# A change to a kernel

A Trainium2 kernel in raw Bass. Each change is traced through the code before it is run; then its result is given, and at the end why.

## The inputs

From the reference program:

~~~python
D_MODEL = 1024
BATCH = 1
SEQ = 512
DEPTH = 1
DEC_BATCH = 8
DEC_SEQ = 4
PAST_LEN = 4096
PAGE_SIZE = 128
RET_HEADS = 4
RET_QK_DIM = D_MODEL // 8
RET_V_DIM = D_MODEL // 4
RET_CHUNK = 128
RET_THETA = 10000.0
RET_QK = RET_HEADS * RET_QK_DIM
RET_V = RET_HEADS * RET_V_DIM
ATT_GROUPS = ((128, 1), (512, 4), (2048, 16))
N_GROUPS = 3
ATT_HEADS = 4
ATT_HEAD_DIM = 64
ROPE_DIM = ATT_HEAD_DIM // 4
ROPE_THETA = 500000.0
BAND_BLOCK = 128
ATT_W = N_GROUPS * ATT_HEADS * ATT_HEAD_DIM
ATT_OUT = ATT_HEADS * ATT_HEAD_DIM
D_FF = 2816
CONV_W = 3
EPS = 1e-6
IN_WIDTHS = (RET_QK, RET_QK, RET_V, RET_V, ATT_W, ATT_W, ATT_W, D_MODEL, D_MODEL)
D_IN = 2 * RET_QK + 2 * RET_V + 3 * ATT_W + 2 * D_MODEL
kernel_name = 'hybrid_retention_dilated_attn_convffn_step'
F32 = jnp.float32
_drawn_inputs = setup_inputs
def setup_inputs(seed: int = 0) -> dict:
    key = jax.random.key(seed)
    ks = jax.random.split(key, 24)
    nrm = jax.random.normal
    L = DEPTH
    def gain(k):
        return 1.0 + 0.02 * nrm(k, (L, D_MODEL), F32)
    def win_len(w):
        return min(w, PAST_LEN)
    return {
        'x_prompt': nrm(ks[0], (BATCH, SEQ, D_MODEL), F32),
        'x_sample': nrm(ks[1], (DEC_BATCH, DEC_SEQ, D_MODEL), F32),
        'cache_kv_g0': nrm(ks[2], (L, DEC_BATCH, win_len(ATT_GROUPS[0][0]), 2, ATT_HEADS, ATT_HEAD_DIM), F32),
        'cache_kv_g1': nrm(ks[3], (L, DEC_BATCH, win_len(ATT_GROUPS[1][0]), 2, ATT_HEADS, ATT_HEAD_DIM), F32),
        'cache_kv_g2': nrm(ks[4], (L, DEC_BATCH, win_len(ATT_GROUPS[2][0]), 2, ATT_HEADS, ATT_HEAD_DIM), F32),
        'state_ret': 0.5 * nrm(ks[5], (L, DEC_BATCH, RET_HEADS, RET_QK_DIM, RET_V_DIM), F32),
        'state_conv': nrm(ks[6], (L, DEC_BATCH, CONV_W - 1, 2 * D_FF), F32),
        'norm_mix_pre': gain(ks[7]),
        'w_in': nrm(ks[8], (L, D_MODEL, D_IN), F32) * D_MODEL ** -0.5,
        'w_branch_ret': nrm(ks[9], (L, RET_V, D_MODEL), F32) * RET_V ** -0.5,
        'w_branch_attn': nrm(ks[10], (L, ATT_OUT, D_MODEL), F32) * ATT_OUT ** -0.5,
        'w_out': nrm(ks[11], (L, D_MODEL, D_MODEL), F32) * D_MODEL ** -0.5,
        'norm_mix_post': gain(ks[12]),
        'norm_ffn_pre': gain(ks[13]),
        'w_ffn_up': nrm(ks[14], (L, D_MODEL, 2 * D_FF), F32) * D_MODEL ** -0.5,
        'conv_w': nrm(ks[15], (L, CONV_W, 2 * D_FF), F32) * CONV_W ** -0.5,
        'conv_b': 0.02 * nrm(ks[16], (L, 2 * D_FF), F32),
        'w_ffn_down': nrm(ks[17], (L, D_FF, D_MODEL), F32) * D_FF ** -0.5,
        'norm_ffn_post': gain(ks[18]),
    }
def setup_inputs(seed=0):
    import zlib
    import numpy as np
    out = dict(_drawn_inputs(seed))
    spreads = {}
    factors = {'norm_mix_post': 3.51, 'norm_ffn_pre': 2.754, 'conv_b': 3.427, 'norm_ffn_post': 5.004}
    for name, (base, spread) in spreads.items():
        noise = np.random.default_rng([zlib.crc32(name.encode()), seed]).standard_normal(out[name].shape)
        drawn = base * np.exp(spread * noise) if base else spread * noise
        out[name] = __import__('jax').numpy.asarray(drawn.astype(out[name].dtype))
    for name, factor in factors.items():
        out[name] = (out[name] * factor).astype(out[name].dtype)
    return out
~~~

## The kernel

This version passes the check below. Parts that the changes do not touch are left out, as marked.

~~~python
import itertools
import math
from contextlib import ExitStack
import numpy as np
import concourse.bass as bass
from concourse import mybir
D = 1024
KT = D // 128
SEQ = 512
NB = 8
DT = 4
TS = NB * DT
NTOK = SEQ + TS
HALF = NTOK // 2
TILES = 5
PAST = 4096
RH, DK, DV, CHUNK = 4, 128, 256, 128
# ... lines 18 to 20 left out
FT = DFF // 128
# ... lines 22 to 24 left out
S_RET, S_ATT, S_RG, S_GB, S_GA, S_BA = 0, 16, 34, 42, 58, 66
S_OUT = S_BA + 2
S_UP = S_OUT + 8
S_DN = S_UP + 2 * FT
NSLOT = S_DN + FT
BA_W = 256
BLOCKS = ([(S_RET + 4 * n, 4, 2, 512) for n in range(4)] + [(S_ATT + 4 * n, 4, 2, 512) for n in range(4)]
          + [(S_ATT + 16, 2, 4, 256)] + [(S_RG + 4 * n, 4, 2, 512) for n in range(2)]
          + [(S_OUT + 4 * n, 4, 2, 512) for n in range(2)] + [(S_DN + 11 * n, 11, 2, 512) for n in range(2)])
# ... lines 34 to 39 stand in the diff
def rows(i):
    return 128 if i < 4 else TS
def cols(i):
    return slice(128 * i, 128 * i + rows(i))
def band_blocks(qb):
    return range(max(qb - 1, 0), qb + 1)
# ... lines 46 to 54 left out
def psum_uses():
    order = []
    for i in range(TILES):
        for half in range(2):
            order.append((("x", i, half), 5 + (2 * i + half) % 3))
    turned = lambda b: [(("t", b, i), 5 + i % 3) for i in range(TILES)]
    order += turned(BLK_RQ) + turned(BLK_RK)
    for c in range(4):
        order.append((("S", c), 5))
        if c == 0:
            order.append((("Ss",), 6))
# ... lines 66 to 72 left out
    for n in range(1, 9):
        order += [(("pt", n - 1, e), 6 + e) for e in range(2)]
        if n < 8:
            order += [(("s", n, e), 4 + e) for e in range(2)]
            order.append((("o", n - 1), 4))
    order += [(("st",), 4), (("sn",), 5), (("o", 7), 4), (("sp",), 6), (("spn",), 4), (("sv",), 7), (("so",), 5)]
    order += [(("ba", n, half), 5 + (2 * n + half) % 3) for n in range(KT) for half in range(2)]
    order.append((("os",), 5))
    for p, i in enumerate(NORM_ORDER):
        for half in range(2):
            order.append((("h2", i, half), 5 + (2 * p + half) % 3))
    order += [(("cv", j), 5 + j % 3) for j in range(2 * FT // 4)]
    seen, out = {}, {}
    for key, bank in order:
# ... lines 87 to 91 left out
SPLIT_NO = {k: n for n, k in enumerate(SPLIT_KEYS)}
# ... lines 93 to 159 left out
def build_layer(nc, a, o):
    F, R = mybir.dt.float32, mybir.dt.float32r
# ... lines 162 to 166 left out
    T1h = sb("T1h", 0, [128, KT, NTOK], R)
    T1l = sb("T1l", 4352, [128, KT, NTOK], R)
    T1s = sb("T1s", 8704, [128, KT, TS])
# ... lines 170 to 184 left out
    ss_n, rt_n, rs_n = (col(90 + 15 * k, 15) for k in range(3))
# ... lines 186 to 188 left out
    X = (STAT + 144 + 7) // 8 * 8
# ... lines 190 to 262 left out
    xo = sb("xo", X, [128, TILES, D])
# ... lines 264 to 286 left out
    fo = sb("fo", 0, [128, TILES, D])
    gfin = sb("gfin", 5120, [128, D])
# ... lines 289 to 300 left out
    P = [ctx.enter_context(nc.psum_tensor(f"bank{n}", [128, 512], F)) for n in range(8)]
    def sem(name):
        return ctx.enter_context(nc.semaphore(name))
    w_raw = [sem(f"w_raw{n}") for n in range(2)]
    w_hi, w_lo, w_used, w_seen = sem("w_hi"), sem("w_lo"), sem("w_used"), sem("w_seen")
    b_full = sem("b_full")
# ... lines 307 to 315 left out
    g2_in, gfin_in, cvs_in = sem("g2_in"), sem("gfin_in"), sem("cvs_in")
    act_step, dve_step, pool_step = sem("act_step"), sem("dve_step"), sem("pool_step")
# ... lines 318 to 337 left out
    s_max, s_exp, o_row, os_hi, os_lo = (sem(n) for n in ("s_max", "s_exp", "o_row", "os_hi", "os_lo"))
    branch_done = sem("branch_done")
    mix_sum, mix_hi, mix_lo = sem("mix_sum"), sem("mix_hi"), sem("mix_lo")
    n_sq, n_rt, x2_ready, h_ready = sem("n_sq"), sem("n_rt"), sem("x2_ready"), sem("h_ready")
    u_evac = [sem(f"u_evac{n}") for n in range(2)]
    conv_done, tail_done, head_ready, conv_tap = sem("conv_done"), sem("tail_done"), sem("head_ready"), sem("conv_tap")
# ... lines 344 to 350 stand in the diff
        bank, n = USES[key]
        eng.wait_ge(bank_free[bank], n + 1)
    def filled(eng, key):
        bank, n = USES[key]
        eng.wait_ge(bank_full[bank], n + 1)
        return P[bank]
# ... lines 357 to 372 left out
    def _(sp):
        def load_x(i):
            sp.dma_start(xin[0:rows(i), i, :], a["x_prompt"][0, 128 * i:128 * i + 128, :] if i < 4 else
                         a["x_sample"].rearrange("b t d -> (b t) d")).then_inc(x_in[i], 16)
        load_x(0)
        sp.dma_start(gpre[:], a["norm_mix_pre"].broadcast_to([128, D])).then_inc(gpre_in, 16)
        sp.dma_start(ca_t[:, 0:128], a["tables"][:, 0:128]).then_inc(ident_in, 16)
        load_x(1)
        sp.dma_start(wraw[:, 0, :], w_dram[0]).then_inc(w_raw[0], 16)
# ... lines 382 to 384 left out
        sp.dma_start(wraw[:, 1, :], w_dram[1]).then_inc(w_raw[1], 16)
        sp.dma_start(ca_t[:, 128:CA_N], a["tables"][:, 128:CA_N]).then_inc(ca_in, 16)
        sp.dma_start(cr_t[:], a["tables_ret"]).then_inc(cr_in, 16)
        sp.dma_start(convp[:], a["conv_params"]).then_inc(convp_in, 16)
        def load(slot):
            for j in range(2):
                sp.wait_ge(w_lo, slot + (j - 1))
                sp.wait_ge(w_seen, slot + (j - 1))
                src = w_dram[bass.ds(slot + j, 1)].rearrange("a p n -> p (a n)")
                sp.dma_start(wraw[:, j, :], src).then_inc(w_raw[j], 16)
        def move(g, b, piece, pieces):
# ... lines 396 to 399 left out
            sp.dma_start(cut(o[f"s_kv_g{g}"], 0), cut(kv_dram[g], DT * 512)).then_inc(windows_moved, 16)
        def load_beside_moves(first, b0):
            with sp.Fori(0, NB // 2) as it:
# ... lines 403 to 412 left out
        with sp.Fori(0, (S_UP + 2 - 42) // 2) as it:
            load(it * 2 + 42)
        load_beside_moves(S_UP + 2, NB // 2)
        with sp.Fori(0, (NSLOT - S_UP - 42) // 2) as it:
            load(it * 2 + (S_UP + 42))
        sp.wait_ge(k_out, 16 * (NG + 2))
        sp.wait_ge(av_out, 16 * (NG + 1))
        for g in range(NG):
            W = GROUPS[g][0]
            for which in range(2):
                sp.dma_start(o[f"s_kv_g{g}"][0, :, W - DT:W, which].rearrange("b t h d -> b t (h d)"),
# ... lines 424 to 435 stand in the diff
        def step(ins):
            steps[0] += 1
            ins.then_inc(pool_step, 1)
            pool.wait_ge(pool_step, steps[0])
        nc.gpsimd.memset(ss_r[:], 1.0).then_inc(cleared, 1)
        nc.gpsimd.memset(eps[:], EPS).then_inc(cleared, 1)
        nc.gpsimd.memset(vs[:], 0.0).then_inc(cleared, 1)
        nc.gpsimd.memset(qm[:], 0.0).then_inc(cleared, 1)
        for j in range(2):
            pool.wait_ge(w_hi, j + 1)
            nc.gpsimd.tensor_tensor(wlo[:, j, :], wraw[:, j, :], whi[:, j, :].bitcast(F), ALU.subtract).then_inc(w_lo, 1)
# ... lines 447 to 453 left out
        def store_prompt(which, g, prompt, signal):
            order = "(p n) h d -> p n (h d)" if which and g else "(n p) h d -> p n (h d)"
            dst = o[f"p_kv_g{g}"][0, 0, :, which].rearrange(order, p=128)
            pool.dma_start(dst, prompt[:, 4 - min(GROUPS[g][0], SEQ) // 128:4]).then_inc(signal, 16)
        pool.wait_ge(w_used, 2)
# ... lines 459 to 463 left out
        for c in range(4):
            if c:
                filled(pool, ("U", c - 1, 1))
            nc.gpsimd.tensor_tensor(kd[:].rearrange("p (h d) -> p h d", h=RH),
                                    RBk[:, c, :].rearrange("p (h d) -> p h d", h=RH),
                                    crv("kdec").unsqueeze(2).broadcast_to([128, RH, 128]), ALU.mult
# ... lines 470 to 472 left out
            step(nc.gpsimd.tensor_tensor(ks[0:TS], RBk[0:TS, 4, 128 * c:128 * c + 128],
                                         crv("kdecs")[0:TS, c:c + 1].broadcast_to([TS, 128]), ALU.mult))
            nc.gpsimd.tensor_copy(ks3[0:TS], ks[0:TS])
            step(nc.gpsimd.tensor_copy(ks3[TS:2 * TS], ks[0:TS]))
            step(nc.gpsimd.tensor_tensor(ks3[2 * TS:3 * TS], ks[0:TS], ks3[0:TS].bitcast(F), ALU.subtract))
            nc.gpsimd.tensor_tensor(km[0:3 * TS], ks3[0:3 * TS].bitcast(F).unsqueeze(1).broadcast_to([3 * TS, NB, 128]),
                                    crv("kown")[0:3 * TS].unsqueeze(2).broadcast_to([3 * TS, NB, 128]), ALU.mult
# ... lines 480 to 525 left out
        step(nc.gpsimd.memset(qbd[:], 0.0))
        for g in range(NG):
            for hp in range(2):
                for par in range(2):
                    dst = qbd[64 * par:64 * par + 64, g, hp, :].rearrange("p (n h) -> p n h", h=4)[:, :, 2 * hp + par]
                    last = nc.gpsimd.tensor_copy(dst, aqT[64 * par:64 * par + 64, 2 * g + hp, SEQ:NTOK])
        last.then_inc(qbd_ready, 1)
        pool.wait_ge(av_out, 16 * (NG + 1))
        pool.wait_ge(w_used, S_GA)
# ... lines 535 to 556 left out
        for i in range(TILES):
            r = rows(i)
# ... lines 559 to 562 left out
        pool.wait_ge(w_used, S_UP)
# ... lines 564 to 566 left out
        step(nc.gpsimd.memset(ub[:, :, :, 0:2], 0.0))
# ... lines 568 to 578 left out
                    nc.gpsimd.tensor_copy(cvt[:, bass.ds(tile * 18, 2)], ub[:, q, j, SEQ:SEQ + 2])
                    nc.gpsimd.tensor_copy(cvt[:, bass.ds(tile * 18 + 2, 16)].rearrange("p (b t) -> p b t", t=2),
                                          u_s[:, :, 4:6]).then_inc(tail_done, 1)
        for j in range(2 * FT // 4):
            emptied(pool, ("cv", j))
            pool.dma_start(o["p_conv"][0, 0, :, 512 * j:512 * j + 512], cvrow[0:2, j % 2, :]).then_inc(cv_out[j % 2], 16)
# ... lines 585 to 595 stand in the diff
        for n in range(2):
            pool.wait_ge(cv_out[n], 32 * (6 - n))
    @block.scalar
    def _(act):
        steps = [0]
        def step(ins):
            steps[0] += 1
            ins.then_inc(act_step, 1)
            act.wait_ge(act_step, steps[0])
        def w_split(s):
            act.wait_ge(w_raw[s % 2], 16 * (s // 2 + 1))
            if S_OUT <= s <= S_OUT + 4:
                act.wait_ge(w_used, S_BA)
            elif s in (S_OUT + 5, S_UP):
                act.wait_ge(w_used, S_BA + (1 if s == S_UP else 2))
            elif s in (S_OUT + 6, S_OUT + 7):
                act.wait_ge(mix_sum, KT)
            elif s >= 2:
                act.wait_ge(w_used, s - 1)
            nc.scalar.activation(w_halves(s)[0], wraw[:, s % 2, :], ACT.Copy).then_inc(w_hi, 1)
        def split_evac(key, Th, Ts, k0, i):
            b = filled(act, key)
            n = rows(i)
            src = b[:, 0:4 * n].rearrange("p (k n) -> p k n", k=4)
            c = cols(i) if key[0] != "h2" else HEAD_COLS[i]
            ins = nc.scalar.activation(Th[:, k0:k0 + 4, c], src, ACT.Copy)
            if i == 4 and Ts is not None:
                ins = nc.scalar.activation(Ts[:, k0:k0 + 4, :], src, ACT.Copy)
            ins.then_inc(split_hi, 1)
        def tile_end(bi, i):
            if i == 3:
                act.wait_ge(w_used, sum(BLOCKS[bi][:2]))
            else:
                act.wait_ge(b_full, 4 * bi + (2, 3, 4, 0, 1)[i])
        def sample_rows(b, width, dst, scales):
            quarter = width // 4
            ends, at_ = [], 0
            for w, scale in scales:
                at_ += w
                ends.append((at_, scale))
            for j in range(4):
                scale = next(s for end, s in ends if quarter * (j + 1) <= end)
                ins = nc.scalar.activation(dst[:, quarter * j:quarter * j + quarter], b[32 * j:32 * j + TS, 0:quarter],
                                           ACT.Copy, scale=scale)
            return ins
        def evac_block(bi, dst, sample_dst, scales):
            tile_end(bi, 4)
            sample_rows(P[4], BLOCKS[bi][3], sample_dst, scales).then_inc(b_free[4], 1)
            for i in range(4):
                tile_end(bi, i)
                at_ = 0
                for w, scale in scales:
                    ins = nc.scalar.activation(dst(i)[:, at_:at_ + w], P[i][:, at_:at_ + w], ACT.Copy, scale=scale)
                    at_ += w
                ins.then_inc(b_free[i], 1)
        def turn_evac(bi):
            for i in range(TILES):
                b = filled(act, ("t", bi, i))
                n = rows(i)
                src = b[:, 0:4 * n].rearrange("p (k n) -> p k n", k=4)
                if bi == BLK_RQ:
                    parts = ((qT, 0, 0, 4),)
                elif bi == BLK_RK:
                    parts = ((kT, 0, 0, 4),)
                elif bi == BLK_AQ:
                    parts = ((aqT, 0, 0, 4),)
                elif bi == BLK_AQK:
                    parts = ((aqT, 4, 0, 2), (akT, 0, 2, 2))
                else:
                    parts = ((akT, 2, 0, 4),)
                for dst, d0, s0, k in parts:
                    to, of = dst[:, d0:d0 + k, cols(i)], src[:, s0:s0 + k, :]
                    if dst is aqT and i < 4:
# ... lines 669 to 672 left out
        def half_squares(first_bi, x, junk_, base):
            for i in range(TILES):
                r = rows(i)
                if base + i:
                    act.wait_ge(half_sq, base + i)
                act.wait_ge(b_free[i], first_bi + 1)
                nc.scalar.activation(junk_[0:r, 0:512], x[0:r, i, 0:512], ACT.Square, accum_out=ss_h[0:r, i:i + 1]
                                     ).then_inc(half_sq, 1)
            act.wait_ge(half_sq, base + TILES)
# ... lines 682 to 688 stand in the diff
                    src = P[i][:, :]
                else:
                    act.wait_ge(b_free[4], bi + 1)
# ... lines 692 to 703 stand in the diff
                nc.scalar.activation(junk[0:r], xin[0:r, i, :], ACT.Square, accum_out=ss_x[0:r, i:i + 1]).then_inc(x_sq, 1)
# ... lines 705 to 715 stand in the diff
            BLK_RV: (lambda i: vt[:, i, 0:512], ((512, 1.0),)),
            BLK_RV + 1: (lambda i: vt[:, i, 512:1024], ((512, 1.0),)),
            BLK_AQ: (lambda i: RBq[:, i, :], ((512, HD ** -0.5),)),
            BLK_AQK: (lambda i: RBq[:, i, :], ((256, HD ** -0.5), (256, 1.0))),
            BLK_AK: (lambda i: RBq[:, i, :], ((512, 1.0),)),
# ... lines 721 to 755 left out
        for bi in range(BLK_RG):
            first, n = BLOCKS[bi][:2]
            for s in range(n - 1):
                w_split(first + s + 2)
# ... lines 760 to 776 left out
            dst, scales = dests[bi]
            evac_block(bi, dst, sample_dst[bi], scales)
            w_split(first + n + 1)
# ... lines 780 to 784 left out
        for g in range(2):
            bi = BLK_RG + g
            first, n = BLOCKS[bi][:2]
            for s in range(n - 1):
                w_split(first + s + 2)
# ... lines 790 to 795 left out
            sample_rows(P[4], 512, tmp_s[0:TS, :], ((512, 1.0),)).then_inc(b_free[4], 1)
            for j in range(TILES):
                if j == 0:
                    act.wait_ge(b_free[4], bi + 1)
                    dst, src = etmp[0:TS, 0, :], tmp_s[0:TS, :]
                else:
                    tile_end(bi, j - 1)
                    dst, src = etmp[:, j % 2, :], P[j - 1][:, :]
                if j >= 2:
                    act.wait_ge(r_ready, 5 * g + j - 1)
                nc.scalar.activation(dst, src, ACT.Tanh, scale=0.5).then_inc(e_ready, 1)
# ... lines 807 to 830 left out
        for s in range(16):
# ... lines 832 to 842 left out
            if s % 2 == 0:
                act.wait_ge(w_used, S_GB + s + 1)
# ... lines 845 to 847 left out
                nc.scalar.activation(gexp[:, HALF:NTOK], P[1][:, 0:HALF], ACT.Tanh, scale=0.5).then_inc(a_free[0], 1)
# ... lines 849 to 851 left out
        def sample_turned():
# ... lines 853 to 857 left out
            for g in range(2):
                src = b[:, 128 * (g + 1):128 * (g + 2)].rearrange("p (q j h) -> p q j h", q=4, j=8)
                dst = pad1[:, g, :].rearrange("p (q r) -> p q r", q=4)
# ... lines 861 to 873 left out
        for n in range(KT):
# ... lines 875 to 879 left out
            act.wait_ge(w_used, S_GA + n + 1)
            p = n % 2
            nc.scalar.activation(sga[:, n, 0:HALF], P[2 * p][:, 0:HALF], ACT.Tanh, scale=0.5)
            nc.scalar.activation(sga[:, n, HALF:NTOK], P[2 * p + 1][:, 0:HALF], ACT.Tanh, scale=0.5).then_inc(a_free[p], 1)
# ... lines 884 to 895 left out
        def out_evac(i):
            tile_end(BLK_OUT, i)
            nc.scalar.activation(xo[:, i, 0:512], P[i][:, :], ACT.Copy).then_inc(b_free[i], 1)
        def half_square(i):
            r = rows(i)
            act.wait_ge(b_free[i], BLK_OUT + 1)
            nc.scalar.activation(njunk[0:r, 0:512], xo[0:r, i, 0:512], ACT.Square, accum_out=ss_h[0:r, i:i + 1]
                                 ).then_inc(half_sq, 1)
        w_split(S_OUT + 4)
        tile_end(BLK_OUT, 4)
        sample_rows(P[4], 512, xo[0:TS, 4, 0:512], ((512, 1.0),)).then_inc(b_free[4], 1)
# ... lines 907 to 913 left out
        act.wait_ge(half_sq, 1)
        half_square(0)
        w_split(S_OUT + 7)
        for i in (1, 2, 3):
            act.wait_ge(half_sq, i + 1)
            half_square(i)
        act.wait_ge(half_sq, TILES)
# ... lines 921 to 924 left out
        def mixed_root(p):
# ... lines 926 to 930 left out
            else:
                b = filled(act, ("os",))
                sample_rows(b, 512, xo[0:TS, 4, 512:1024], ((512, 1.0),)).then_inc(b_free[4], 1)
# ... lines 934 to 941 left out
        def hidden_root(p):
# ... lines 943 to 945 left out
            nc.scalar.activation(njunk[0:r], xo[0:r, i, :], ACT.Square, accum_out=ss_n[0:r, 5 + i:6 + i]).then_inc(n_sq, 1)
# ... lines 947 to 968 left out
        def columns(at, n, j):
            q, t1 = n % 2, 2 * n + j + 1
            act.wait_ge(w_used, at * 2 + (S_UP + t1))
# ... lines 972 to 976 left out
            nc.scalar.activation(ub[:, q, j, 258:2 + SEQ], P[2 * j + 1][:, 0:256], ACT.Copy).then_inc(u_evac[j], 1)
# ... lines 978 to 1008 left out
        first, n = BLOCKS[BLK_DN][:2]
        for s in range(2 * n):
            if s == n - 1:
                evac_block(BLK_DN, lambda i: fo[:, i, 0:512], fo[0:TS, 4, 0:512], ((512, 1.0),))
            if s == n:
                half_squares(BLK_DN, fo, fjunk, TILES)
            if s == 2 * n - 1:
                tile_end(BLK_DN + 1, 4)
                sample_rows(P[4], 512, fo[0:TS, 4, 512:1024], ((512, 1.0),)).then_inc(b_free[4], 1)
            if first + s + 2 < NSLOT:
                w_split(first + s + 2)
        roots(BLK_DN + 1, fo, fjunk, 10, y_sq, y_rt)
    @block.tensor
    def _(pe):
        mm = nc.tensor.matmul
        def open_bank(key):
# ... lines 1025 to 1027 left out
            return P[bank], bank_full[bank]
        def turn(key, srcs, n, m=128):
            b, full = open_bank(key)
            for k, src in enumerate(srcs):
                last = nc.tensor.transpose(b[0:m, k * n:(k + 1) * n], src, ident[0:n, 0:n])
            last.then_inc(full, 1)
        def b_block(bi, Th, Tl, Ts, between=None, ready=None, operand=None, tail=1, ahead=0):
            first, n, per, w = BLOCKS[bi]
            quarter = w // 4
            def part(i, k, slot, kk):
                st, sp_ = k == 0, k == n * per - 1
                if k == 0:
                    if ready:
                        ready(i)
                    if bi:
                        pe.wait_ge(b_free[i], bi)
                Wh, Wl = whi[:, slot % 2, kk * w:(kk + 1) * w], wlo[:, slot % 2, kk * w:(kk + 1) * w]
                xh, xl = Th(k, cols(i)), Tl(k, cols(i))
                one = mm(P[i][:, 0:w], xh, Wh, start=st, stop=False)
                mm(P[i][:, 0:w], xh, Wl, start=False, stop=False)
                return one, mm(P[i][:, 0:w], xl, Wh, start=False, stop=sp_)
            def sample_part(s):
                slot = first + s
                pe.wait_ge(w_raw[slot % 2], 16 * (slot // 2 + 1))
                if operand:
                    operand(s * per + per - 1)
# ... lines 1054 to 1059 left out
                for kk in range(per):
                    k = s * per + kk
                    for j in range(4):
                        at_ = kk * w + quarter * j
                        made.append(mm(P[4][32 * j:32 * j + TS, 0:quarter], Ts(k), wraw[:, slot % 2, at_:at_ + quarter],
                                       start=k == 0, stop=k == n * per - 1))
                return made
            K = []
            for s in range(n):
                slot = first + s
                late = s == 0 and ready
                pair = range(s, min(s + 2, n)) if s % 2 == 0 else ()
                if not late:
                    for both in pair:
# ... lines 1074 to 1088 stand in the diff
                            last.then_inc(b_full, 1)
                else:
                    for k in K:
                        for i in tiles:
                            one, last = part(i, *k)
                            ones.append(one)
                if late:
                    made = [one for both in pair for one in sample_part(both)]
                    made[0].then_inc(w_used, 1)
                    made[-1].then_inc(w_seen, len(pair))
                else:
                    if pair:
                        ones[0].then_inc(w_seen, len(pair) + (ahead if s + 2 >= n else 0))
                    last.then_inc(w_used, tail if s == n - 1 else 1)
                K = []
                if between:
                    between(s)
        def a_tile(slot, Th, Tl, kt, banks, mid=None, w0=0):
            for half in range(2):
                if half and mid:
                    mid()
                dst = P[banks + half][:, 0:HALF]
                c = slice(HALF * half, HALF * half + HALF)
                for k in range(kt):
                    cut = slice(w0 + 128 * k, w0 + 128 * k + 128)
                    Wh, Wl = whi[:, slot % 2, cut], wlo[:, slot % 2, cut]
                    mm(dst, Wh, Th[:, k, c], start=k == 0, stop=False)
                    mm(dst, Wh, Tl[:, k, c], start=False, stop=False)
                    last = mm(dst, Wl, Th[:, k, c], start=False, stop=k == kt - 1)
            return last
        pe.wait_ge(ident_in, 16)
        def turn_wide(key, src, i, par):
            for half in range(2):
                turn((key, i, half), [src[0:rows(i), par, 128 * k:128 * k + 128] for k in range(4 * half, 4 * half + 4)],
                     rows(i))
# ... lines 1124 to 1126 left out
        T1 = (lambda k, c: T1h[:, k, c], lambda k, c: T1l[:, k, c], lambda k: T1s[:, k, :])
        T1_by_class = (lambda k, c: T1h[:, k, c.start // 128:SEQ:4], lambda k, c: T1l[:, k, c.start // 128:SEQ:4], T1[2])
        def turn_block(bi):
            src = RBk if bi == BLK_RK else RBq
            for i in range(TILES):
                pe.wait_ge(rope_done, 5 * ROPE_BLOCKS.index(bi) + i + 1)
                turn(("t", bi, i), [src[0:rows(i), i, 128 * k:128 * k + 128] for k in range(4)], rows(i))
# ... lines 1134 to 1146 left out
        def outputs(c):
# ... lines 1148 to 1151 left out
            for j in range(2):
                b, full = open_bank(("O", c, j))
                for e in range(2):
                    h = 2 * j + e
                    dst = b[:, DV * e:DV * e + DV]
                    last = mm(dst, PT[:, h, :], vt[:, c, DV * h:DV * h + DV], start=True, stop=c == 0)
                    if c:
                        last = mm(dst, qd[:, h, :], state[:, h, :], start=False, stop=True)
# ... lines 1160 to 1220 left out
        def att_scores(n):
# ... lines 1222 to 1224 left out
            for g in (1, 2):
                for r in range(4):
                    for e in range(2):
                        half = slice(64 * e, 64 * e + 64)
# ... lines 1229 to 1232 left out
            for e in range(2):
                half = slice(64 * e, 64 * e + 64)
# ... lines 1235 to 1271 left out
        for s in range(16):
            slot, n = S_GB + s, s // 2
# ... lines 1274 to 1293 left out
            pe.wait_ge(w_lo, slot + 1)
            if n:
                pe.wait_ge(a_free[s % 2], n)
            if s % 2 == 0:
                a_tile(slot, T1h, T1l, KT, 0, middle).then_inc(w_used, 1)
            else:
                a_tile(slot, rTh, rTl, KT, 2, middle).then_inc(w_used, 1)
# ... lines 1301 to 1343 left out
        for n in range(KT):
# ... lines 1345 to 1348 left out
            pe.wait_ge(w_lo, S_GA + n + 1)
            pe.wait_ge(a_free[n % 2], 8 + n // 2)
            a_tile(S_GA + n, T1h, T1l, KT, 2 * (n % 2)).then_inc(w_used, 1)
# ... lines 1352 to 1361 left out
        def branch(n):
            slot, w0 = S_BA + n // 4, BA_W * (n % 4)
            pe.wait_ge(w_lo, slot + 1)
            for half in range(2):
                b, full = open_bank(("ba", n, half))
                dst = b[:, 0:HALF]
# ... lines 1368 to 1375 left out
        def branch_slot_done(n):
            emptied(pe, ("ba", n, 1))
            pe.sem_inc(w_used, 1)
        def out_sample(bi, s, b):
            first, n, per, w = BLOCKS[bi]
            slot, quarter = first + s, w // 4
            pe.wait_ge(w_raw[slot % 2], 16 * (slot // 2 + 1))
# ... lines 1383 to 1389 left out
        def out_tile(bi, i, s, seen=0, full=False):
            first, n, per, w = BLOCKS[bi]
            hi, lo = w_halves(first + s)
            for kk in range(per):
# ... lines 1394 to 1398 left out
                if full and kk == 0:
                    one.then_inc(b_full, 1)
# ... lines 1401 to 1409 left out
        def out_step(s):
            pe.wait_ge(mix_lo, 2 * s + 2)
            last = out_sample(BLK_OUT, s, P[4])
            last.then_inc(b_full if s == 3 else w_seen, 1)
            if s == 3:
                second_sample(0)
            pe.wait_ge(w_lo, S_OUT + s + 1)
            for i in range(4):
# ... lines 1418 to 1420 left out
                if s == 3:
                    if i < 3:
                        last.then_inc(b_full, 1)
                    else:
                        last.then_inc(w_used, 4)
# ... lines 1426 to 1444 left out
        def out_rows(p, turned):
            i = NORM_ORDER[p]
            pe.wait_ge(b_free[i], BLK_OUT + 1)
            for s in range(4):
                if p == 1:
                    pe.wait_ge(w_lo, S_OUT + 4 + s + 1)
# ... lines 1451 to 1455 left out
            if i == 3:
                last.then_inc(w_used, 4)
            else:
                last.then_inc(b_full, 1)
# ... lines 1460 to 1463 left out
        def up_half(j, half):
            at_, width = UP_HALVES[half]
            dst = P[2 * j + half][:, 0:width]
# ... lines 1467 to 1481 left out
        pe.wait_ge(w_lo, S_UP + 1)
# ... lines 1483 to 1486 left out
        pe.wait_ge(w_lo, S_UP + 2)
# ... lines 1488 to 1494 left out
        up_half(0, 1).then_inc(w_used, 1)
        up_half(1, 1).then_inc(w_used, 1)
        def up_pair(at, n):
            for j in range(2):
                pe.wait_ge(w_lo, at * 2 + (S_UP + 2 * n + j + 1))
                pe.wait_ge(u_evac[j], at + (n + 1))
                up_half(j, 0)
                up_half(j, 1).then_inc(w_used, 1)
# ... lines 1503 to 1519 left out
        b_block(BLK_DN, lambda k, c: fh[:, k, c], lambda k, c: fl[:, k, c], lambda k: fs[:, k, :], between=conv_tail,
                operand=lambda k: pe.wait_ge(f_lo, k + 2))
        b_block(BLK_DN + 1, lambda k, c: fh[:, k, c], lambda k, c: fl[:, k, c], lambda k: fs[:, k, :], tail=2)
    @block.vector
    def _(dve):
        v = nc.vector
        steps = [0]
        def step(ins):
            steps[0] += 1
            ins.then_inc(dve_step, 1)
            dve.wait_ge(dve_step, steps[0])
        def w_split(s):
            dve.wait_ge(w_hi, s + 1)
            hi, lo = w_halves(s)
            v.tensor_tensor(lo, wraw[:, s % 2, :], hi.bitcast(F), ALU.subtract).then_inc(w_lo, 1)
        def split_evac(key, Th, Tl, k0, i):
            b = filled(dve, key)
            n = rows(i)
            dve.wait_ge(split_hi, SPLIT_NO[key] + 1)
            src = b[:, 0:4 * n].rearrange("p (k n) -> p k n", k=4)
            c = cols(i) if key[0] != "h2" else HEAD_COLS[i]
            hi = Th[:, k0:k0 + 4, c].bitcast(F)
            v.tensor_tensor(Tl[:, k0:k0 + 4, c], src, hi, ALU.subtract).then_inc(bank_free[USES[key][0]], 1)
        def norm_scale(out, x, root, rs, gain):
            step(v.reciprocal(rs, root))
            return v.scalar_tensor_tensor(out, x, rs, gain, ALU.mult, ALU.mult)
        rope_tiles = [0]
        def rope(bi):
            buf = RBk if bi == BLK_RK else RBq
            for i in range(TILES):
                r = rows(i)
# ... lines 1551 to 1554 left out
                if bi in (BLK_RQ, BLK_RK):
# ... lines 1556 to 1559 left out
                    v.tensor_tensor(ropet[0:r, 0, :].rearrange("p (k d) -> p k d", k=8),
                                    buf[0:r, i, :].rearrange("p (k d) -> p k d", k=8), cos, ALU.mult)
                    for side in range(2):
                        last = v.tensor_tensor(tn[:, :, side, :], x[:, :, 1 - side, :],
                                               sin[:, side, :].unsqueeze(1).broadcast_to([r, RH, 64]), ALU.mult)
                    step(last)
                    v.tensor_tensor(buf[0:r, i, :], ropet[0:r, 0, :], ropet[0:r, 1, :], ALU.add).then_inc(rope_done, 1)
                else:
# ... lines 1568 to 1570 left out
                    cos = cav("acos", TILES)[0:r, i, :].unsqueeze(1).broadcast_to([r, 8, 16])
                    sin = cav("asin", TILES)[0:r, i, :]
                    v.tensor_tensor(tc, x, cos, ALU.mult)
                    for side in range(2):
                        last = v.tensor_tensor(tn[:, :, 8 * side:8 * side + 8], x[:, :, 8 - 8 * side:16 - 8 * side],
                                               sin[:, 8 * side:8 * side + 8].unsqueeze(1).broadcast_to([r, 8, 8]), ALU.mult)
# ... lines 1577 to 1592 stand in the diff
        dve.wait_ge(cleared, 4)
        def decayed(c):
            key = ("S", c)
            b = filled(dve, key)
            if c:
                filled(dve, ("O", c - 1, 1))
                v.tensor_tensor(qd[:], qT[:, :, cols(c)], crv("qdec", RH), ALU.mult).then_inc(qd_ready, 1)
            v.tensor_tensor(PT[:], b[:, :].rearrange("p (h n) -> p h n", h=RH), crv("decT", RH), ALU.mult
                            ).then_inc(bank_free[USES[key][0]], 1)
            if c == 0:
                b = filled(dve, ("Ss",))
                v.tensor_tensor(PTs[0:TS], b[0:TS, 0:128].rearrange("p (h n) -> p h n", h=RH), crv("decTs", RH)[0:TS], ALU.mult
# ... lines 1605 to 1607 left out
        def state_update(c, j):
            key = ("U", c, j)
            b = filled(dve, key)
            for e in range(2):
# ... lines 1612 to 1615 left out
                else:
                    ins = v.scalar_tensor_tensor(state[:, h, :], state[:, h, :], GAMMA_CHUNK[h], src, ALU.mult, ALU.add)
            ins.then_inc(bank_free[USES[key][0]], 1)
        def sample_queries(h):
            if h >= 2:
                filled(dve, ("Os", h - 2))
            dst = bass.AP(qm, (h % 2) * 256, [[512, 128], [36, NB], [1, DT]])
            v.tensor_tensor(dst, qT[:, h, SEQ:NTOK].rearrange("p (b t) -> p b t", t=DT),
                            crv("qdecs", RH)[:, h, :].rearrange("p (b t) -> p b t", t=DT), ALU.mult).then_inc(qm_ready, 1)
# ... lines 1625 to 1627 left out
        def new_sample_states(h):
            for p in range(4):
                key = ("Us", h, p)
                b = filled(dve, key)
                v.scalar_tensor_tensor(S0[:, p], S0[:, p], GAMMA_STEP[h], b[:, :].rearrange("p (e n) -> p e n", e=2),
                                       ALU.mult, ALU.add).then_inc(bank_free[USES[key][0]], 1)
            if h + 2 < RH:
                sample_queries(h + 2)
        for bi in range(BLK_RG):
            first, n = BLOCKS[bi][:2]
            for s in range(n - 1):
                w_split(first + s + 2)
# ... lines 1640 to 1646 left out
            w_split(first + n + 1)
# ... lines 1648 to 1651 left out
            if bi == BLK_AV2:
                dve.wait_ge(rt_ready, 1)
                step(v.reciprocal(rs_r[:], rt_r[:]))
                step(v.tensor_scalar(rs_r[:], rs_r[:], 0.5, None, ALU.mult))
        def gate_tile(g, j):
            dve.wait_ge(e_ready, 5 * g + j + 1)
            if j:
                i = j - 1
                t, out, r = etmp[:, j % 2, :], vt[:, i, :], 128
                v.scalar_tensor_tensor(t, t, 1.0, P[i][:, :], ALU.add, ALU.mult).then_inc(b_free[i], 1)
                dve.wait_ge(b_free[i], BLK_RG + g + 1)
            else:
                i = 4
                t, out, r = etmp[0:TS, 0, :], vs[0:TS, :], TS
                step(v.scalar_tensor_tensor(t, t, 1.0, tmp_s[0:TS, :], ALU.add, ALU.mult))
# ... lines 1667 to 1673 left out
        def sample_piece():
# ... lines 1675 to 1682 left out
            v.tensor_reduce(sTk[:, g, 16 * b + 4 * t:16 * b + 4 * t + 8], prod[:].rearrange("p (k d) -> p k d", d=HD), AX.X,
                            ALU.add).then_inc(s_step, 1)
# ... lines 1685 to 1698 left out
        def score_max(n):
# ... lines 1700 to 1703 left out
            for e in range(2):
# ... lines 1705 to 1710 left out
                v.tensor_scalar(nm[:, e:e + 1], mx[:, e, 0:1], -1.0, None, ALU.mult).then_inc(maxed, 1)
        def normalise(n):
            w = score_width(n // 2)
            for e in range(2):
                dve.wait_ge(exped, 2 * n + e + 1)
                step(v.reciprocal(rden[:, e:e + 1], den[:, e:e + 1]))
                v.tensor_scalar(sc[:, e, 0:w], sc[:, e, 0:w], rden[:, e:e + 1], None, ALU.mult).then_inc(probs, 1)
# ... lines 1718 to 1729 left out
        for s in range(16):
# ... lines 1731 to 1741 left out
            if s % 2:
                dve.wait_ge(w_used, S_GB + s + 1)
# ... lines 1744 to 1747 left out
        def sample_softmax():
# ... lines 1749 to 1756 left out
            v.tensor_scalar(nm[:, 0:1], rden[:, 0:1], -1.0, None, ALU.mult).then_inc(s_max, 1)
            dve.wait_ge(s_exp, 1)
            step(v.reciprocal(rden[:, 1:2], den[:, 0:1]))
            v.tensor_scalar(srow[:], srow[:], rden[:, 1:2], None, ALU.mult).then_inc(s_probs, 1)
        def sample_own_head():
            b = filled(dve, ("sv",))
            v.tensor_tensor(osel[:], b[:, 0:256].rearrange("p (h d) -> p h d", h=AH),
                            cav("hsel").unsqueeze(2).broadcast_to([128, AH, HD]), ALU.mult).then_inc(bank_free[7], 1)
            emptied(dve, ("sv",))
            v.tensor_reduce(orow[:], osel[:].rearrange("p h d -> p d h"), AX.X, ALU.add).then_inc(o_row, 1)
# ... lines 1767 to 1780 left out
        def branch_gated(n):
# ... lines 1782 to 1791 left out
            v.tensor_tensor(mtmp[:, n % 3, :], mtmp[:, n % 3, :], mixr[:, n, :], ALU.add).then_inc(mix_sum, 1)
# ... lines 1793 to 1799 left out
        def half_means(count):
            dve.wait_ge(half_sq, count)
            v.tensor_scalar(ss_h[:, 0:4], ss_h[:, 0:4], 1.0 / D, EPS, ALU.mult, ALU.add)
            v.tensor_scalar(ss_h[0:TS, 4:5], ss_h[0:TS, 4:5], 1.0 / D, EPS, ALU.mult, ALU.add).then_inc(half_bias, 1)
        def scaled(out, x, i, at_, gain, signal):
            r = rows(i)
            rs = rs_n[0:r, at_ + i:at_ + i + 1]
            step(v.reciprocal(rs, rt_n[0:r, at_ + i:at_ + i + 1]))
            src = P[i][:, :] if i < 4 else x[0:r, 4, 512:1024]
            ins = v.scalar_tensor_tensor(out[0:r, 512:1024], src, rs, gain[0:r, 512:1024], ALU.mult, ALU.mult)
            if i < 4:
                ins.then_inc(b_free[i], 1)
            v.scalar_tensor_tensor(out[0:r, 0:512], x[0:r, i, 0:512], rs, gain[0:r, 0:512], ALU.mult, ALU.mult
                                   ).then_inc(signal, 1)
# ... lines 1814 to 1818 left out
        def mixed(p):
# ... lines 1820 to 1822 left out
            scaled(tmpn[:, p % 2, :], xo, i, 0, gpost, x_scaled)
            dve.wait_ge(x_again[i], 16)
            dve.wait_ge(x_scaled, p + 1)
            v.tensor_tensor(xo[0:r, i, :], tmpn[0:r, p % 2, :], xr[0:r, i, :], ALU.add).then_inc(x2_ready, 1)
        def hidden(p):
            i = NORM_ORDER[p]
            r = rows(i)
# ... lines 1830 to 1832 left out
            norm_scale(hn[0:r, p % 2, :], xo[0:r, i, :], rt_n[0:r, 5 + i:6 + i], rs_n[0:r, 5 + i:6 + i], gffn[0:r]
                       ).then_inc(h_ready, 1)
        def hidden_lo(p):
            for half in range(2):
                split_evac(("h2", NORM_ORDER[p], half), T1h, T1l, 4 * half, NORM_ORDER[p])
# ... lines 1838 to 1849 left out
        w_split(S_UP + 1)
# ... lines 1851 to 1856 left out
        with dve.Fori(0, up_loop) as it:
            for q in range(2):
                for j in range(2):
                    t1 = 2 * q + j + 1
                    dve.wait_ge(w_hi, it * 4 + (S_UP + t1 + 2))
                    v.tensor_tensor(wlo[:, j, :], wraw[:, j, :], whi[:, j, :].bitcast(F), ALU.subtract).then_inc(w_lo, 1)
# ... lines 1863 to 1869 left out
                    v.tensor_scalar(cb[:, j, 0:CW], ub[:, q, j, 2:UW], tap(2), tap(3), ALU.mult, ALU.add).then_inc(conv_tap, 1)
                    dve.wait_ge(conv_tap, it * 8 + (2 * t1 - 1))
                    v.scalar_tensor_tensor(cb[:, j, 0:CW], ub[:, q, j, 1:UW - 1], tap(1), cb[:, j, 0:CW], ALU.mult, ALU.add
                                           ).then_inc(conv_tap, 1)
                    dve.wait_ge(conv_tap, it * 8 + 2 * t1)
                    v.scalar_tensor_tensor(cb[:, j, 0:CW], ub[:, q, j, 0:UW - 2], tap(0), cb[:, j, 0:CW], ALU.mult, ALU.add
# ... lines 1876 to 1879 left out
                v.tensor_tensor(cb[:, 0, 0:CW], cb[:, 0, 0:CW], cb[:, 1, 0:CW], ALU.mult).then_inc(f_done, 1)
# ... lines 1881 to 1892 left out
            v.tensor_copy(cvrow[0:18, j % 2, :], b[0:18, :]).then_inc(bank_free[USES[key][0]], 1)
        first, n = BLOCKS[BLK_DN][:2]
        for s in range(2 * n):
            if s == 2 * n - 1:
                half_means(2 * TILES)
            if first + s + 2 < NSLOT:
# ... lines 1899 to 1912 stand in the diff
_OUTS = (("y_prompt", (1, SEQ, D)), ("y_sample", (NB, DT, D)),
         ("p_kv_g0", (1, 1, 128, 2, AH, HD)), ("p_kv_g1", (1, 1, 512, 2, AH, HD)), ("p_kv_g2", (1, 1, 512, 2, AH, HD)),
         ("p_ret", (1, 1, RH, DK, DV)), ("p_conv", (1, 1, 2, 2 * DFF)),
         ("s_kv_g0", (1, NB, 128, 2, AH, HD)), ("s_kv_g1", (1, NB, 512, 2, AH, HD)), ("s_kv_g2", (1, NB, 2048, 2, AH, HD)),
         ("s_ret", (1, NB, RH, DK, DV)), ("s_conv", (1, NB, 2, 2 * DFF)))
def weight_stream(w_in, w_branch_ret, w_branch_attn, w_out, w_ffn_up, w_ffn_down):
    def b_slots(w, per):
        k, n = w.shape
        return w.reshape(k // (128 * per), per, 128, n).transpose(0, 2, 1, 3).reshape(-1, 128, per * n)
# ... lines 1922 to 1927 left out
    parts = [b_slots(ret[:, 512 * n:512 * n + 512], 2) for n in range(4)]
    parts += [b_slots(att[:, 512 * n:512 * n + 512], 2) for n in range(4)]
    parts.append(b_slots(att[:, 2048:], 4))
    parts += [b_slots(rg[:, 512 * n:512 * n + 512], 2) for n in range(2)]
    parts.append(np.stack([a_slots(gr), a_slots(w_branch_ret)], 1).reshape(-1, 128, SLOT))
    parts.append(a_slots(ga))
    parts.append(a_slots(w_branch_attn).reshape(2, 4, 128, BA_W).transpose(0, 2, 1, 3).reshape(2, 128, SLOT))
    parts += [b_slots(w_out[:, 512 * n:512 * n + 512], 2) for n in range(2)]
    up = a_slots(w_ffn_up)
    parts.append(np.stack([up[:FT], up[FT:]], 1).reshape(-1, 128, SLOT))
    parts += [b_slots(w_ffn_down[:, 512 * n:512 * n + 512], 2) for n in range(2)]
    return np.concatenate(parts, 0)
# ... lines 1940 to 1959 left out
~~~

## The check

Each version is built for the chip and then run in the instruction-level simulator with its race detector on. The run must end, and the outputs must be finite and agree with the reference within bounds. A version can fail by a data race, a semaphore race, a deadlock, NaN or inf, wrong values, a read of memory that it has not written, or a refusal by the build. The simulator fills memory that was never written with NaN and refuses most reads of bytes that still belong to an earlier tile.

## Change 1, to the kernel above

~~~diff
--- before.py
+++ after.py
@@ -34,6 +34,7 @@
 BLK_RQ, BLK_RK, BLK_RV, BLK_AQ, BLK_AQK, BLK_AK, BLK_AV, BLK_AV2, BLK_RG, BLK_OUT, BLK_DN = 0, 1, 2, 4, 5, 6, 7, 8, 9, 11, 13
 ROPE_BLOCKS = (BLK_RQ, BLK_RK, BLK_AQ, BLK_AQK, BLK_AK)
 NORM_ORDER = (4, 0, 1, 2, 3)
+LAST_ORDER = (4, 0, 1, 2, 3)
 ROOTS = {key: n + 1 for n, key in enumerate((("m", 0), ("m", 1), ("h", 0), ("h", 1), ("m", 2), ("h", 2), ("m", 3), ("h", 3), ("m", 4), ("h", 4)))}
 HEAD_COLS = {0: slice(0, 128), 1: slice(128, 256), 4: slice(256, 288), 2: slice(288, 416), 3: slice(416, 544)}
 UP_HALVES = ((0, 288), (288, 256))
@@ -344,7 +345,6 @@
     gelu_done, f_done, f_hi, f_lo = sem("gelu_done"), sem("f_done"), sem("f_hi"), sem("f_lo")
     half_sq, half_bias, x_scaled = sem("half_sq"), sem("half_bias"), sem("x_scaled")
     y_sq, y_rt, y_ready = sem("y_sq"), sem("y_rt"), sem("y_ready")
-    y_scaled, y_half = sem("y_scaled"), sem("y_half")
     y_out = sem("y_out")
     cv_out = [sem(f"cv_out{n}") for n in range(2)]
     def emptied(eng, key):
@@ -424,12 +424,13 @@
                              new_kv_dram[:, which, 256 * g:256 * g + 256].rearrange("(b t) n -> b t n", b=NB)
                              ).then_inc(windows_moved, 16)
         sp.wait_ge(windows_moved, 16 * (NB * (8 + 2 + 1) + 2 * NG))
-        for i in range(TILES):
-            sp.wait_ge(y_ready, i + 1)
-            sp.wait_ge(y_half, i + 1)
+        for p, i in enumerate(LAST_ORDER):
             dst = o["y_prompt"][0, 128 * i:128 * i + 128, :] if i < 4 else o["y_sample"].rearrange("b t d -> (b t) d")
-            sp.dma_start(dst, fo[0:rows(i), i, :]).then_inc(y_out, 16)
-        sp.wait_ge(y_out, 16 * TILES)
+            parts = ((0, 512), (512, 1024)) if p == TILES - 1 else ((0, 1024),)
+            for c0, c1 in parts:
+                sp.wait_ge(y_ready, 2 * p + c1 // 512)
+                sp.dma_start(dst[:, c0:c1], fo[0:rows(i), i, c0:c1]).then_inc(y_out, 16)
+        sp.wait_ge(y_out, 16 * (TILES + 1))
     @block.gpsimd
     def _(pool):
         steps = [0]
@@ -585,11 +586,6 @@
             pool.dma_start(o["s_conv"][0].rearrange("b t n -> (b t) n")[:, 512 * j:512 * j + 512], cvrow[2:18, j % 2, :]
                            ).then_inc(cv_out[j % 2], 16)
         pool.dma_start(gfin[:], a["norm_ffn_post"].broadcast_to([128, D])).then_inc(gfin_in, 16)
-        for i in range(TILES):
-            pool.wait_ge(y_scaled, i + 1)
-            r = rows(i)
-            nc.gpsimd.tensor_tensor(fo[0:r, i, 0:512], fo[0:r, i, 0:512], xo[0:r, i, 0:512], ALU.add
-                                    ).then_inc(y_half, 1)
         pool.wait_ge(state_out_done, 16)
         pool.wait_ge(k_out, 16 * (NG + 2))
         pool.wait_ge(av_out, 16 * (NG + 1))
@@ -682,7 +678,7 @@
             step(nc.scalar.activation(junk_[:, 0:1], eps[:, 0:1], ACT.Sqrt))
         def roots(bi, x, junk_, at_, squared, rooted):
             act.wait_ge(half_bias, 2)
-            for i in range(TILES):
+            for p, i in enumerate(LAST_ORDER):
                 r = rows(i)
                 if i < 4:
                     tile_end(bi, i)
@@ -692,12 +688,12 @@
                     src = x[0:r, 4, 512:1024]
                 nc.scalar.activation(junk_[0:r, 0:512], src, ACT.Square, accum_out=ss_n[0:r, at_ + i:at_ + i + 1]
                                      ).then_inc(squared, 1)
-                act.wait_ge(squared, i + 1)
+                act.wait_ge(squared, p + 1)
                 nc.scalar.activation(rt_n[0:r, at_ + i:at_ + i + 1], ss_n[0:r, at_ + i:at_ + i + 1], ACT.Sqrt, scale=1.0 / D,
                                      bias=ss_h[0:r, i:i + 1]).then_inc(rooted, 1)
         act.wait_ge(cleared, 2)
         step(nc.scalar.activation(rt_x[:, 0:1], eps[:, 0:1], ACT.Sqrt))
-        for i in range(TILES + 2):
+        for i in range(TILES + 1):
             if i < TILES:
                 r = rows(i)
                 act.wait_ge(x_in[i], 16)
@@ -705,11 +701,13 @@
                 act.wait_ge(x_sq, i + 1)
                 nc.scalar.activation(rt_x[0:r, i:i + 1], ss_x[0:r, i:i + 1], ACT.Sqrt, scale=1.0 / D,
                                      bias=eps[0:r, 0:1]).then_inc(x_rt, 1)
-            if i >= 2:
+            if i == 1:
+                w_split(0)
+            if i:
                 for half in range(2):
-                    split_evac(("x", i - 2, half), T1h, T1s, 4 * half, i - 2)
-            if i in (1, 2):
-                w_split(i - 1)
+                    split_evac(("x", i - 1, half), T1h, T1s, 4 * half, i - 1)
+            if i == 2:
+                w_split(1)
         dests = {
             BLK_RQ: (lambda i: RBq[:, i, :], ((512, 1.0),)),
             BLK_RK: (lambda i: RBk[:, i, :], ((512, DK ** -0.5),)),
@@ -1074,15 +1072,22 @@
                         made = sample_part(both)
                     if s % 2 == 0 and s + 2 >= n:
                         made[-1].then_inc(b_full, 1)
-                pe.wait_ge(w_lo, slot + 1)
+                last_two = tail == 2 and s == n - 1
+                if not last_two:
+                    pe.wait_ge(w_lo, slot + 1)
                 K += [(s * per + kk, slot, kk) for kk in range(per)]
                 if tail == 2 and s == n - 2:
                     continue
                 tiles = range(4)
                 ones = []
+                if last_two:
+                    for i in range(2):
+                        for k in K[:per]:
+                            ones.append(part(i, *k)[0])
+                    pe.wait_ge(w_lo, slot + 1)
                 if s == n - 1 or late:
                     for i in tiles:
-                        for k in K:
+                        for k in K[per:] if last_two and i < 2 else K:
                             one, last = part(i, *k)
                             ones.append(one)
                         if s == n - 1 and i != 3:
@@ -1577,16 +1582,16 @@
                     step(last)
                     v.tensor_tensor(x, tc, tn, ALU.add).then_inc(rope_done, 1)
         dve.wait_ge(gpre_in, 16)
-        for i in range(TILES + 2):
+        for i in range(TILES + 1):
             if i < TILES:
                 r = rows(i)
                 dve.wait_ge(x_rt, i + 1)
                 if i >= 2:
                     filled(dve, ("x", i - 2, 1))
                 norm_scale(xn[0:r, i % 2, :], xin[0:r, i, :], rt_x[0:r, i:i + 1], rs_x[0:r, i:i + 1], gpre[0:r]).then_inc(x_norm, 1)
-            if i >= 2:
+            if i:
                 for half in range(2):
-                    split_evac(("x", i - 2, half), T1h, T1l, 4 * half, i - 2)
+                    split_evac(("x", i - 1, half), T1h, T1l, 4 * half, i - 1)
         dve.wait_ge(w_lo, 2)
         dve.wait_ge(ca_in, 16)
         dve.wait_ge(cr_in, 16)
@@ -1899,14 +1904,22 @@
                 w_split(first + s + 2)
             if s < 11:
                 conv_rows(s)
-        dve.wait_ge(gfin_in, 16)
-        for i in range(TILES):
+            if 0 <= s - (2 * n - 1 - TILES) < TILES:
+                i = s - (2 * n - 1 - TILES)
+                dve.wait_ge(half_sq, 2 * TILES)
+                dve.wait_ge(gfin_in, 16)
+                step(v.tensor_tensor(fo[0:rows(i), i, 0:512], fo[0:rows(i), i, 0:512], gfin[0:rows(i), 0:512], ALU.mult))
+        for p, i in enumerate(LAST_ORDER):
             r = rows(i)
-            dve.wait_ge(y_rt, i + 1)
-            scaled(fo[:, i, :], fo, i, 10, gfin, y_scaled)
-            dve.wait_ge(y_scaled, i + 1)
-            v.tensor_tensor(fo[0:r, i, 512:1024], fo[0:r, i, 512:1024], xo[0:r, i, 512:1024], ALU.add
-                            ).then_inc(y_ready, 1)
+            rs = rs_n[0:r, 10 + i:11 + i]
+            dve.wait_ge(y_sq, p + 1)
+            src = P[i][:, :] if i < 4 else fo[0:r, 4, 512:1024]
+            step(v.tensor_tensor(fo[0:r, i, 512:1024], src, gfin[0:r, 512:1024], ALU.mult))
+            dve.wait_ge(y_rt, p + 1)
+            step(v.reciprocal(rs, rt_n[0:r, 10 + i:11 + i]))
+            for half in range(2):
+                c = slice(512 * half, 512 * half + 512)
+                v.scalar_tensor_tensor(fo[0:r, i, c], fo[0:r, i, c], rs, xo[0:r, i, c], ALU.mult, ALU.add).then_inc(y_ready, 1)
     ctx.close()
 _INS = ("x_prompt", "x_sample", "cache_kv_g0", "cache_kv_g1", "cache_kv_g2", "state_ret", "norm_mix_pre",
         "norm_mix_post", "norm_ffn_pre", "norm_ffn_post")
~~~

### Trace

1. The hunks, in order.
 - `LAST_ORDER = (4, 0, 1, 2, 3)` is a new constant.
 - Semaphores `y_scaled` and `y_half` go.
 - SP's final loop follows `LAST_ORDER`, waits on `y_ready` alone and stores the last tile in two halves; `y_out` is awaited at 16 * 6.
 - Pool's add of `fo` and `xo` for columns 0:512 goes.
 - ACT `roots` follows `LAST_ORDER` and waits `squared` at `p + 1`.
 - ACT and DVE prologues run `TILES + 1` trips and evacuate tile `i - 1`.
 - `b_block` with `tail == 2` runs slot n-2 on tiles 0 and 1 before it waits `w_lo` for the last slot.
 - DVE multiplies `fo[..., 0:512]` by `gfin` inside the down-projection loop; its final loop is rewritten.

2. Prologue, ACT. Trip 0: Square and Sqrt of tile 0. Trip 1: the same for tile 1, `w_split(0)`, `split_evac(("x",0,half))`. Trip 2: tile 2, split of tile 1, `w_split(1)`. Trip 5: split of tile 4 only. Can it wait on itself? The split of tile 0 needs `bank_full` from PE, which needs DVE's `x_norm` for tile 0, which needs `x_rt` 1, given in trip 0. In trip 4 the split of tile 3 needs `x_rt` 4, given in trip 3. Every dependence points to an earlier trip.

3. Prologue, DVE. Trip 1 normalises tile 1 into `xn[1]` and evacuates tile 0 after `split_hi`. Trip 2 waits `filled(("x",0,1))` before overwriting `xn[0]`; PE transposes complete in order, so both halves of tile 0 have been read. Trip 2's norm needs `x_rt` 3, which ACT gives after its split of tile 0, already fed by `x_norm` 1. Banks: tile 0 takes 5 and 6, tile 1 takes 7 and 5. PE's second use of 5 needs DVE's release of (x,0,0), which comes in trip 1 without needing tile 1's transposes. The cycle suspected here does not exist. `SPLIT_NO` order is kept, since tiles are still split 0 to 4, half 0 then 1.

4. Pool in the prologue waits `w_hi` 1 then 2, and ACT still issues slots 0 then 1. DVE's `w_lo` wait of 2 is still reached.

5. `b_block`, DN+1: n = 11, per = 2, tail = 2. At s = 9 `last_two` is false, so `w_lo` for slot 9 is awaited, K gets k = 18 and 19, then `continue`. At s = 10 the pair is (10,), the sample part runs and `made[-1]` raises `b_full`. K then has four entries. `K[:per]` is slot 9's pair, run on tiles 0 and 1. Then `w_lo` for slot 10 is awaited. The loop `K[per:] if last_two and i < 2 else K` gives tiles 0 and 1 k = 20, 21 and tiles 2 and 3 k = 18 to 21. Each tile gets 18, 19, 20, 21 once, in order; the stop flag is at 21 and the start at 0. Banks 0 and 1 interleave, but they are separate banks, so no zero region is shared.

6. Do counts move? `b_full` rises for sample, tile 0, 1, 2 as `(2, 3, 4, 0, 1)[i]` expects. Tile 3's last matmul gives `w_used` 2. `ones[0]` is, as before, a slot 9 matmul and carries `w_seen` 1; it still follows the sample matmuls in the PE queue, and the Trainium skill's TensorE page says matmuls start and complete in program order. No load follows NSLOT either. Slot 10's split needs only slot 8 used, and slot 8 was released at s = 8, so the new early work and the delayed wait cannot lock.

7. DVE's early gain. `s - (22 - 1 - 5)` lies in 0..4 for s = 16 to 20, giving i = 0 to 4. Has everybody finished with raw `fo[..., 0:512]`? The waiter is `half_sq` at 10. ACT's `half_squares(BLK_DN, fo, fjunk, TILES)` runs at its s = 11, each Square after `b_free[i]` at `BLK_DN + 1`, so both the evacuation and the raw read precede the multiply. The mean square still comes from ungained data, as it must.

8. Could those waits hang? `half_sq` 10 needs DN complete on PE, which needs `w_lo` through block slot 10, issued by DVE at s = 8. `gfin_in` needs Pool past the conv rows: 2 * 22 // 4 = 11 of them, all given by DVE for s < 11. Pool waits on nothing that DVE gives after s = 10. `gfin` occupies 5120 to 6143, right after `fo`'s 5 * 1024 words, so the multiply cannot touch it. `half_means` at s = 21 comes after all five multiplies and feeds ACT's `half_bias` 2; ACT needs it only in `roots`.

9. ACT `roots`: p = 0 is tile 4 and waits `b_free[4]` at `bi + 1`, given by `sample_rows` at s = 21. For p = 1 to 4, `tile_end` on tiles 0 to 3 in PE's order. `squared` is 1 to 5 in issue order, so `p + 1` names the right Square; the Sqrt reads `ss_n` and `ss_h` columns indexed by i. Only 32 rows are used for tile 4.

10. DVE's last loop: `y_sq` at `p + 1` precedes the read of `P[i]`. Does ACT still touch that bank? The Square is ACT's only read of it, and `y_sq` rises on its completion. ACT's next Square uses another bank, and PE never returns to a finished bank. That answers the PSUM collision suspicion. For tile 4 the in-place product on `fo[..., 512:1024]` follows the Square's read through the same wait. PSUM is one input and `gfin` the other, which meets the one-PSUM-input rule.

11. Same-engine hazards. The PSUM page's skill companion on VectorE says a DRAIN does not make a read-after-write safe. The `gfin` product is inside `step`, the reciprocal is inside `step`, and the first-half product was stepped at s = 16 to 20. Each final `scalar_tensor_tensor` therefore reads settled `fo` and `rs`. Its arithmetic is (fo * gfin) * rs + xo, the old scaling then add. `xo` was completed in `mixed`, and `x2_ready` and the later hidden norm chain stand between.

12. Removed Pool block: its add is now half = 0 in DVE, so no half loses its residual. The dropped `b_free[i]` increments of `scaled` have no later printed waiter.

13. SP: p = 0 waits `y_ready` 2, p = 3 waits 8, p = 4 waits 9 for 0:512 and 10 for 512:1024. DVE raises `y_ready` twice per tile in half order, so 9 is tile 3's first half. Six DMAs give 96, equal to `16 * (TILES + 1)`. While the first half is being stored, DVE writes columns 512:1024 only, which are disjoint.

14. Weighing: no fault was found. The riskiest new access is DVE reading `P[i]` straight after ACT's Square, closed by `dve.wait_ge(y_sq, p + 1)`; next is the early in-place gain, closed by `dve.wait_ge(half_sq, 2 * TILES)`. The forecast is that it passes.

Verdict before the run: it passes the check (chance of passing: 88 in 100).

### Result

The version passed the check. It also gave the right result on a Trainium2 chip.

## Why change 1 passed

A near version failed with a data race:

~~~text
PsumBankConflict: PSUM bank conflict (core 0): DVE READ(bank0) and the earlier Activation READ(bank0) both use PSUM bank 0, partitions 0-31, and nothing orders them: the earlier instruction is Activation instruction #754 and engine DVE is only synchronized with Activation instructions through #753.
Prior Instruction I-2344 : ACT Activation wait:S[b_full]>=58 out=[dt.float32@fjunk_144_set:[[1024, 128], [1, 512]], dt.float32@stat_57_set+100:[[144, 128], [1, 1]]] in=[dt.float32@bank0_set:[[512, 128], [1, 512]], 0, 1, 0] func=ActivationFunctionType.Square  update:S[y_sq]++1
[cut]
~~~

From that version to this one:

~~~diff
--- before.py
+++ after.py
@@ -1913,13 +1913,6 @@
             r = rows(i)
             rs = rs_n[0:r, 10 + i:11 + i]
-            if i < 4:
-                if i == 3:
-                    dve.wait_ge(w_used, NSLOT)
-                else:
-                    dve.wait_ge(b_full, 4 * (BLK_DN + 1) + 2 + i)
-                src = P[i][:, :]
-            else:
-                dve.wait_ge(y_sq, 1)
-                src = fo[0:r, 4, 512:1024]
+            dve.wait_ge(y_sq, p + 1)
+            src = P[i][:, :] if i < 4 else fo[0:r, 4, 512:1024]
             step(v.tensor_tensor(fo[0:r, i, 512:1024], src, gfin[0:r, 512:1024], ALU.mult))
             dve.wait_ge(y_rt, p + 1)
~~~

The change could most easily have broken where DVE takes the second half of tiles 0 to 3 straight from `P[i]`. ACT reads the same bank in `roots` for the `Square` that feeds `y_sq`. The new final loop holds DVE back with `dve.wait_ge(y_sq, p + 1)`. That count rises when the Square of the p-th tile of `LAST_ORDER` completes, so the two reads of one bank are never open together.

The near version waited for PE only: `dve.wait_ge(b_full, 4 * (BLK_DN + 1) + 2 + i)`. With `BLK_DN` 13 and i = 0 that is 58, the same `S[b_full]>=58` that the message shows on the ACT Square. Both engines were released by one event, and nothing ordered one after the other. The message names DVE and ACT reads of bank0, partitions 0-31, the Square updating `S[y_sq]`, and DVE synchronized only through #753, likely the Sqrt for tile 4, awaited by `y_rt` at p = 0.

The rule comes from the message and from the Trainium skill's PSUM page: two engines on one bank and quadrant collide, reads against reads included. The page adds that colliding readers mostly get wrong data, so the near version would likely be harmed on a chip (not run).

The trace in hindsight. The forecast was right. Step 10 decided it: it named the bank shared by ACT's Square and DVE's product, and closed it with `y_sq` at `p + 1`, the very line that the near version lacked. The recounts hold: k = 18 to 21 for the last two slots, s = 16 to 20 for the early gain, `w_lo` of block slot 10 given at s = 8, `y_ready` 8, 9 and 10, and `y_out` 96. Step 12 rested partly on left-out lines, since it speaks only of printed waiters on `b_free[i]`. The simulator's pass settles that doubt and the deadlock doubts of steps 2, 3, 6 and 8 for the simulator; the chip run separately gave the right result.

To carry over. When a change lets a second engine read a PSUM bank directly, check that it waits on the other reader's completion and not only on the matmul that filled the bank, because two reads of one bank and quadrant also collide.
